# A change to a kernel

A Trainium2 kernel in raw Bass. Each change is traced through the code before it is run; then its result is given, and at the end why.

## The inputs

From the reference program:

~~~python
D_MODEL = 1024
BATCH = 1
SEQ = 256
DEPTH = 2
MEM_LEN = 256
BLK = 128
ROPE_THETA = 10000.0
EPS = 1e-6
NEG_INF = -1e30
A_HEADS = 8
A_KV_HEADS = 2
A_HEAD_DIM = 64
A_WINDOW = 128
B_HEADS = 8
B_Q_RANK = 256
B_KV_RANK = 128
B_NOPE = 64
B_ROPE = 32
B_V = 64
M_HEADS = 4
M_HEAD_DIM = 128
D_FF = 3584
N_EXPERTS = 8
TOP_K = 2
N_BRANCHES = 3
BRANCH_WIDTH = 512
IN_SIZES = (A_HEADS * A_HEAD_DIM,
            A_KV_HEADS * A_HEAD_DIM,
            A_KV_HEADS * A_HEAD_DIM,
            B_Q_RANK,
            B_KV_RANK,
            B_ROPE,
            M_HEADS * M_HEAD_DIM,
            N_BRANCHES * D_MODEL)
IN_WIDTH = 512 + 128 + 128 + 256 + 128 + 32 + 512 + 3 * 1024
kernel_name = "hybrid_gated_swa_mla_mem_moe_encoder"
_drawn_inputs = setup_inputs
def setup_inputs(seed: int = 0) -> dict:
    key = jax.random.key(seed)
    ks = jax.random.split(key, 24)
    n_dense = (DEPTH + 1) // 2
    n_moe = DEPTH // 2
    def w(k, shape, fan_in):
        return jax.random.normal(k, shape, jnp.float32) * (fan_in ** -0.5)
    def gain(k, shape):
        return 1.0 + 0.02 * jax.random.normal(k, shape, jnp.float32)
    x = jax.random.normal(ks[0], (BATCH, SEQ, D_MODEL), jnp.float32)
    mem = jax.random.normal(ks[1], (BATCH, MEM_LEN, D_MODEL), jnp.float32)
    positions = (jax.random.randint(ks[2], (BATCH, 1), 0, SEQ, dtype=jnp.int32)
                 + jnp.arange(SEQ, dtype=jnp.int32)[None, :])
    return {
        "x": x,
        "mem": mem,
        "positions": positions,
        "g_mix": gain(ks[3], (DEPTH, D_MODEL)),
        "w_in": w(ks[4], (DEPTH, D_MODEL, IN_WIDTH), D_MODEL),
        "g_q_lat": gain(ks[5], (DEPTH, B_Q_RANK)),
        "w_uq": w(ks[6], (DEPTH, B_Q_RANK, B_HEADS * (B_NOPE + B_ROPE)), B_Q_RANK),
        "g_kv_lat": gain(ks[7], (DEPTH, B_KV_RANK)),
        "w_ukv": w(ks[8], (DEPTH, B_KV_RANK, B_HEADS * (B_NOPE + B_V)), B_KV_RANK),
        "sink": 0.5 * jax.random.normal(ks[9], (DEPTH, A_HEADS), jnp.float32),
        "w_mem_kv": w(ks[10], (DEPTH, D_MODEL, 2 * M_HEADS * M_HEAD_DIM), D_MODEL),
        "w_branch": w(ks[11], (DEPTH, N_BRANCHES, BRANCH_WIDTH, D_MODEL), BRANCH_WIDTH),
        "w_out": w(ks[12], (DEPTH, D_MODEL, D_MODEL), D_MODEL),
        "g_ffn": gain(ks[13], (DEPTH, D_MODEL)),
        "w_gate_dense": w(ks[14], (n_dense, D_MODEL, D_FF), D_MODEL),
        "w_up_dense": w(ks[15], (n_dense, D_MODEL, D_FF), D_MODEL),
        "w_down_dense": w(ks[16], (n_dense, D_FF, D_MODEL), D_FF),
        "w_router": w(ks[17], (n_moe, D_MODEL, N_EXPERTS), D_MODEL),
        "w_gate_exp": w(ks[18], (n_moe, N_EXPERTS, D_MODEL, D_FF), D_MODEL),
        "w_up_exp": w(ks[19], (n_moe, N_EXPERTS, D_MODEL, D_FF), D_MODEL),
        "w_down_exp": w(ks[20], (n_moe, N_EXPERTS, D_FF, D_MODEL), D_FF),
        "g_mem": gain(ks[21], (D_MODEL,)),
        "g_final": gain(ks[22], (D_MODEL,)),
    }
def setup_inputs(seed=0):
    import zlib
    import numpy as np
    out = dict(_drawn_inputs(seed))
    spreads = {}
    factors = {'g_mix': 8.0,
     'g_q_lat': 8.0,
     'g_kv_lat': 3.746,
     'sink': 8.0,
     'g_mem': 8.0,
     'g_final': 7.991,
     'g_ffn': 3.373}
    for name, (base, spread) in spreads.items():
        noise = np.random.default_rng([zlib.crc32(name.encode()), seed]).standard_normal(out[name].shape)
        drawn = base * np.exp(spread * noise) if base else spread * noise
        out[name] = __import__('jax').numpy.asarray(drawn.astype(out[name].dtype))
    for name, factor in factors.items():
        out[name] = (out[name] * factor).astype(out[name].dtype)
    return out
~~~

## The kernel

This version passes the check below. Parts that the changes do not touch are left out, as marked.

~~~python
from contextlib import ExitStack
import concourse.bass as bass
from concourse import mybir
F32 = mybir.dt.float32
F32R = mybir.dt.float32r
I32 = mybir.dt.int32
U32 = mybir.dt.uint32
ALU = mybir.AluOpType
ACT = mybir.ActivationFunctionType
AX = mybir.AxisListType
P = 128
TOK = 256
NT = TOK // P
D = 1024
KD = D // P
DEPTH = 2
A_HEADS, A_KV, A_DIM = 8, 2, 64
B_HEADS, B_NOPE, B_ROPE, B_V = 8, 64, 32, 64
B_QK = B_NOPE + B_ROPE
Q_RANK, KV_RANK = 256, 128
M_HEADS, M_DIM = 4, 128
D_FF = 3584
FF_GROUP = 512
GROUPS = D_FF // FF_GROUP
EXPERTS = 8
SLOTS = 128
BRANCHES = 3
EPS = 1e-6
MASKED = -1e30
THETA = 10000.0
COL_QA = 0
COL_KVCQ = A_HEADS * A_DIM
COL_CKVKR = COL_KVCQ + 2 * A_KV * A_DIM + Q_RANK
COL_QM = COL_CKVKR + KV_RANK + B_ROPE
COL_GATES = COL_QM + M_HEADS * M_DIM
CHUNK = 1024
RAW = 6
DEEP = 12
SPLIT = 4
FFN_CHUNKS = 3 * GROUPS * 4
PAIR_CHUNKS = 24
assert FFN_CHUNKS % DEEP == 0 and FFN_CHUNKS % SPLIT == 0
assert PAIR_CHUNKS % RAW == 0 and PAIR_CHUNKS % SPLIT == 0
TWO_PI_HI = 6.28125
TWO_PI_MID = 0.0019350051879882812
TWO_PI_LO = 3.01991598196e-07
ROUND = 12582912.0
PI_BELOW = 3.1415925
class Tally:
    def __init__(self):
        self.count = {}
        self.events = {}
        self.body = None
    def add(self, name, key, n=1):
        self.count[name] = self.count.get(name, 0) + n
        self.events[name, key] = [self.count[name], 0, 1]
        if self.body is not None:
            self.body.append((name, key))
    def enter_loop(self):
        self.body, self.start = [], dict(self.count)
    def leave_loop(self, times):
        per = {n: c - self.start.get(n, 0) for n, c in self.count.items()}
        for name, key in self.body:
            self.events[name, key][1:] = per[name], times
        for n, c in per.items():
            self.count[n] += c * (times - 1)
        self.body = None
    def after(self, name, key, it=0):
        base, per, _ = self.events[name, key]
        return base + it * per
    def last(self, name, key):
        base, per, times = self.events[name, key]
        return base + (times - 1) * per
    def before(self, name, key, it=0):
        return self.after(name, key, it) - 1
def mixer_chunks(l):
    return ([("qa", l, c) for c in range(4)] + [("kvcq", l, c) for c in range(4)]
            + [("ckvkr", l, c) for c in range(2)] + [("qm", l, c) for c in range(4)]
            + [("uq", l, c) for c in range(2)] + [("ukv", l, 0)]
            + [("gate", l, g, c) for g in range(6) for c in range(4)]
            + [("branch", l, h, i, c) for h in range(2) for i in range(BRANCHES) for c in range(2)]
            + [("out", l, n, c) for part in range(2) for n in range(2) for c in (2 * part, 2 * part + 1)])
def group_order():
    steps = [("GU", 0)]
    for g in range(1, GROUPS):
        steps += [("GU", g), ("D", g - 1)]
    return steps + [("D", GROUPS - 1)]
def group_chunks(tag, kind, g):
    if kind == "GU":
        return [(tag, "G", g, c) for c in range(4)] + [(tag, "U", g, c) for c in range(4)]
    return [(tag, "D", g, c) for c in range(4)]
def build_tally():
    tl = Tally()
    areas, full_by, free_by, prior, latest = {}, {}, {}, {}, {}
    def psum(key, area, full=None, free=None):
        areas[key] = area
        if full is None:
            full = (f"psum_full{area}", key)
            tl.add(*full)
        if free is None:
            free = (f"psum_free{area}", key)
            tl.add(*free)
        full_by[key], free_by[key] = full, free
        prior[key], latest[area] = latest.get(area), key
    def split(key, area, full=None):
        psum(key, area, full)
        tl.add("hi_copied", key)
    tiles, experts_from = {}, [0]
    def chunks(keys):
        for key in keys:
            n = tl.count.get("chunk", 0)
            if key[0] == "moe":
                n -= experts_from[0]
                tiles[key] = RAW + n % DEEP if n % DEEP < DEEP - RAW else (experts_from[0] + n - (DEEP - RAW)) % RAW
            else:
                tiles[key] = n % RAW
            tl.add("chunk", key)
            tl.add(f"loaded{tiles[key]}", key)
        return "chunk", keys[-1]
    def transposed(name):
        for a in range(2):
            for half in range(2):
                tl.add("hi_copied", (*name, 2 * a + half))
                tl.add("hT_split", (*name, 2 * a + half))
            psum((*name, a, "area"), a, free=("hT_split", (*name, 2 * a + 1)))
# ... lines 126 to 129 left out
    for l in range(DEPTH):
# ... lines 131 to 172 left out
        if l == 0:
            def dense_step(kind, g, tag):
                last_chunk = chunks(group_chunks(tag, kind, g))
                if kind == "GU":
                    for name in ("silu_done", "act_ready", "hi_copied", "act_split"):
                        tl.add(name, (tag, g))
                    psum((tag, "G", g), 0, ("chunk", (tag, "G", g, 3)), ("silu_done", (tag, g)))
                    psum((tag, "U", g), 1, last_chunk, ("act_ready", (tag, g)))
                return last_chunk
            dense_step("GU", 0, "dense")
            tl.enter_loop()
            for tag, kind, g in dense_pair():
# ... lines 185 to 190 left out
        else:
            psum(("router",), 2)
            tl.add("turns_ready", "turns")
            psum(("rank",), 3, free=("turns_ready", "turns"))
            psum(("zero",), 2)
            tl.add("routed", "first")
            split(("gather", "first"), 3)
            experts_from[0] = tl.count["chunk"]
            tl.enter_loop()
            tl.add("routed", "onehot_w")
            tl.add("routed", "onehot")
            for kind, g in group_order():
                last_chunk = chunks(group_chunks("moe", kind, g))
                if kind == "GU":
                    tl.add("silu_done", ("moe", g))
                    tl.add("act_ready", ("moe", g))
                    psum(("moe", "GU", g), 0, last_chunk, ("act_ready", ("moe", g)))
                    if g == 0:
                        for t in range(NT):
                            tl.add("x_added", ("scatter", t))
                            psum(("scatter", t), (3, 2)[t], free=("x_added", ("scatter", t)))
                        split(("moe", "T", 0), 1)
                    if g == 1:
                        psum(("T_back",), 1)
                elif g + 1 < GROUPS:
                    split(("moe", "T", g + 1), 1)
                    if g + 1 == GROUPS - 1:
                        split(("gather", "next"), 3)
            tl.leave_loop(EXPERTS)
    return tl, areas, full_by, free_by, prior, tiles
def dense_pair():
    return [("pair", "GU", 1), ("pair", "D", 0), ("pair", "GU", 2), ("pair", "D", 1)]
def attention_units():
    return [("A", j) for j in range(4)] + [("B", j) for j in range(4)] + [("M", j) for j in range(2)]
def y_place(u):
    kind, j = attention_units()[u]
    return {"A": (j, 1), "B": (4 + j, 1), "M": (8 + 2 * j, 2)}[kind]
def attention_steps():
    gates = [(g, c) for g in range(6) for c in range(4)]
    n = len(attention_units())
    steps = []
    for u in range(n + 2):
        step = []
        if u < n:
            step.append(("QK", u))
        if gates:
            step.append(("gate", gates.pop(0)))
        if u >= 2:
            step.append(("PV", u - 2))
        if 1 <= u <= n:
            step.append(("T", u - 1))
        if gates:
            step.append(("gate", gates.pop(0)))
        steps.append(step)
    assert not gates
    return steps
def trunk_kernel(nc, A, inv_freq, out):
    tl, areas, full_by, free_by, prior, tiles = build_tally()
    units = attention_units()
    with ExitStack() as ctx:
        def sem(name):
            return ctx.enter_context(nc.semaphore(name))
        def sb_in(scope):
            return lambda name, shape, dt=F32: scope.enter_context(nc.sbuf_tensor(name, shape, dt))
        sb = sb_in(ctx)
        raw = [sb(f"raw{i}", [P, CHUNK]) for i in range(RAW)]
        whi = [sb(f"whi{i}", [P, CHUNK], F32R) for i in range(SPLIT)]
        wlo = [sb(f"wlo{i}", [P, CHUNK], F32R) for i in range(SPLIT)]
        x = sb("x", [P, NT, D])
        gain = sb("gain", [P, D])
# ... lines 261 to 356 left out
        earlier = sb("earlier", [P, P])
# ... lines 358 to 378 left out
        ps = [ctx.enter_context(nc.psum_tensor(f"ps{a}", [P, CHUNK], F32)) for a in range(4)]
# ... lines 380 to 385 left out
        psum_free = [sem(f"psum_free{a}") for a in range(4)]
        hi_copied = sem("hi_copied")
# ... lines 388 to 420 left out
        y_copied = sem("y_copied")
# ... lines 422 to 436 left out
        def wait_full(eng, key, it=0):
            name, event = full_by[key]
            eng.wait_ge(counters[name], tl.after(name, event, it))
        def wait_free(eng, key):
            if prior[key] is not None:
                name, event = free_by[prior[key]]
                eng.wait_ge(counters[name], tl.last(name, event))
        def wait_free_in_loop(eng, key, it):
            a = areas[key]
            eng.wait_ge(psum_free[a], tl.before(f"psum_free{a}", key, it))
        def wait_read(eng, key, it=0):
            name, event = free_by[key]
            eng.wait_ge(counters[name], tl.after(name, event, it))
        def area(key):
            return ps[areas[key]]
        def chunk_no(key, it=0):
            return tl.before("chunk", key, it)
        def slot(key):
            return tl.before("chunk", key)
        def tile(key):
            return tiles[key]
# ... lines 458 to 468 left out
        def chunk_source(key, it=0):
# ... lines 470 to 511 left out
        def chunk_view(key, tile):
            kind = key[0]
            if kind == "ckvkr":
                return tile[:, 0:4 * (KV_RANK + B_ROPE)].rearrange("p (k n) -> p k n", k=4)
            if kind == "uq":
                return tile[:, 0:B_HEADS * B_QK]
            if kind == "ukv" or key[1] == "D":
                return tile[:, :]
            return tile[:, :].rearrange("p (k n) -> p k n", k=2)
        def chunk_width(key):
            return {"ckvkr": 4 * (KV_RANK + B_ROPE), "uq": B_HEADS * B_QK}.get(key[0], CHUNK)
# ... lines 523 to 526 left out
        moe_loop = [c for kind, g in group_order() for c in group_chunks("moe", kind, g)]
        DENSE_TURNS = (GROUPS - 1) // 2
# ... lines 529 to 532 left out
            def load(key, it=0, weights_of=None):
                depth = DEEP if key[0] == "moe" else RAW
                if not isinstance(it, int) or slot(key) >= RAW:
                    sp.wait_ge(chunk_split, chunk_no(key, it) - depth + 1)
                src = chunk_source(key, it if weights_of is None else weights_of)
                sp.dma_start(chunk_view(key, raw[tile(key)]), src).then_inc(chunk_loaded[tile(key)], 16)
# ... lines 539 to 562 left out
            def load_gain(n, row):
                if n:
                    pool.wait_ge(norm_done, 2 * n)
                pool.dma_start(gain[:, :], row.partition_broadcast(P)).then_inc(gain_loaded, 16)
# ... lines 567 to 585 left out
            def rstd_of(n):
                pool.wait_ge(meansq_ready, n + 1)
                nc.gpsimd.tensor_tensor(rstd[:, :], meansq[:, :], power[:, 0:NT], ALU.pow).then_inc(rstd_ready, 1)
# ... lines 589 to 618 left out
        def _(eng):
            s = nc.scalar
            def hi_of(key, it=0):
                n = slot(key)
                w = chunk_width(key)
                loads, loads_per_turn, _ = tl.events[f"loaded{tile(key)}", key]
                eng.wait_ge(chunk_loaded[tile(key)], 16 * loads + it * (16 * loads_per_turn))
                if not isinstance(it, int) or n >= SPLIT:
                    eng.wait_ge(chunk_used, chunk_no(key, it) - SPLIT + 1)
                s.activation(whi[n % SPLIT][:, 0:w], raw[tile(key)][:, 0:w], ACT.Copy).then_inc(chunk_hi, 1)
            def copy_hi(key, dst, src, it=0):
                wait_full(eng, key, it)
                s.activation(dst, src, ACT.Copy).then_inc(hi_copied, 1)
            def copy_out(key, dst, src, it=0):
                wait_full(eng, key, it)
                a = areas[key]
                s.activation(dst, src, ACT.Copy).then_inc(psum_free[a], 1)
            def squares(src, added=None):
                for half in range(2):
                    for t in range(NT):
                        if added is not None:
                            eng.wait_ge(x_added, tl.after("x_added", added(half, t)))
                        cols = slice(512 * half, 512 * (half + 1))
                        s.activation(junk[:, t, cols], src[:, t, cols], ACT.Square,
                                     accum_out=sumsq[:, half, t:t + 1]).then_inc(sumsq_ready, 1)
            def transposed(name):
                for a in range(2):
                    wait_full(eng, (*name, a, "area"))
                    for half in range(2):
                        k = 4 * a + 2 * half
                        s.activation(hT_hi[:, k:k + 2, :].rearrange("p k n -> p (k n)"),
                                     ps[a][:, 512 * half:512 * (half + 1)], ACT.Copy).then_inc(hi_copied, 1)
# ... lines 651 to 673 left out
            for l in range(DEPTH):
                todo = mixer_chunks(l)
                done = [2 if l == 0 else 0]
                def ahead(key, more=3):
                    upto = min(len(todo), todo.index(key) + 1 + more)
                    for k in todo[done[0]:upto]:
                        hi_of(k)
                    done[0] = max(done[0], upto)
# ... lines 682 to 722 left out
                def exps(u):
                    kind, j = units[u]
                    eng.wait_ge(max_ready, l * len(units) + u + 1)
                    if kind == "A":
                        for q in range(4):
# ... lines 728 to 763 left out
                for g in range(6):
                    eng.wait_ge(psum_free[3], tl.after("psum_free3", ("gate", l, g)))
                    part = gates[:, 4 * g:4 * g + 4, :]
                    s.activation(part, part, ACT.Sigmoid).then_inc(gates_ready, 1)
# ... lines 768 to 780 left out
                if l == 0:
                    for key in dense_first[2:SPLIT]:
                        hi_of(key)
                transposed(("hT", 2 * l + 1))
                if l == 0:
                    def dense_silu(tag, g, it=0):
                        wait_full(eng, (tag, "G", g), it)
                        if tag == "pair":
                            eng.wait_ge(act_ready, tl.before("act_ready", (tag, g), it))
                        s.activation(silu[:, :, :], ps[0][:, :].rearrange("p (a n) -> p a n", a=4),
                                     ACT.Silu).then_inc(silu_done, 1)
                    def dense_hi(tag, g, pair, it=0):
                        eng.wait_ge(act_ready, tl.after("act_ready", (tag, g), it))
                        s.activation(actT_hi[pair][:, :, :], act[:, :, :], ACT.Copy).then_inc(hi_copied, 1)
                    for key in dense_first[SPLIT:7]:
                        hi_of(key)
                    dense_silu("dense", 0)
                    hi_of(dense_first[7])
                    dense_hi("dense", 0, 0)
                    with s.Fori(0, DENSE_TURNS) as it:
                        for tag, kind, g in dense_pair():
                            keys = group_chunks(tag, kind, g)
                            if kind == "GU":
                                for key in keys[0:7]:
                                    hi_of(key, it)
                                dense_silu(tag, g, it)
                                hi_of(keys[7], it)
                            else:
                                for key in keys[0:3]:
                                    hi_of(key, it)
                                dense_hi(tag, g + 1, (g + 1) % 2, it)
                                hi_of(keys[3], it)
                    for key in dense_last:
                        hi_of(key)
            eng.wait_ge(router_loaded, 16)
            s.activation(wr_hi[:, :, :], wr[:, :, :], ACT.Copy).then_inc(wr_hi_ready, 1)
            eng.wait_ge(diff_ready, 1)
            s.activation(pair_e[:, :], pair_d[:, :], ACT.Exp).then_inc(ratio_ready, 1)
            copy_hi(("gather", "first"), xg_hi[:, :, :].rearrange("p k n -> p (k n)"), ps[3][:, :])
            wait_full(eng, ("zero",))
            eng.wait_ge(turns_ready, 1)
            turns = s.value_load(turns_i[0:1, 0:1], min_val=EXPERTS, max_val=2 * EXPERTS)
            with s.Fori(0, turns) as e:
                todo_m = list(moe_loop)
                def more(n):
                    for key in todo_m[0:n]:
                        hi_of(key, e)
                    del todo_m[0:n]
                def moe_silu(g):
                    wait_full(eng, ("moe", "GU", g), e)
                    if g:
                        eng.wait_ge(act_ready, tl.after("act_ready", ("moe", g - 1), e))
                    s.activation(silu_m[:, :], ps[0][:, 0:FF_GROUP], ACT.Silu).then_inc(silu_done, 1)
                def moe_hi(g):
                    key = ("moe", "T", g)
                    wait_full(eng, key, e)
                    s.activation(actm_hi[g % 2][:, :, :], ps[1][:, 0:FF_GROUP].rearrange("p (a n) -> p a n", a=4),
                                 ACT.Copy).then_inc(hi_copied, 1)
                more(4)
                eng.wait_ge(chunk_used, chunk_no(moe_loop[0], e))
                s.activation(y_sb[:, :], ps[2][:, :], ACT.Copy).then_inc(y_copied, 1)
                more(6)
                moe_silu(0)
                moe_hi(0)
                for g in range(1, GROUPS):
                    more(8)
                    moe_silu(g)
                    more(4)
                    moe_hi(g)
                copy_hi(("gather", "next"), xg_hi[:, :, :].rearrange("p k n -> p (k n)"), ps[3][:, :], e)
                more(len(todo_m))
            eng.wait_ge(chunk_used, chunk_no(moe_loop[0], turns))
            s.activation(y_sb[:, :], ps[2][:, :], ACT.Copy).then_inc(y_copied, 1)
            for half in range(2):
                for t in range(NT):
                    eng.wait_ge(x_added, tl.after("x_added", ("scatter", t), turns))
                    cols = slice(512 * half, 512 * (half + 1))
                    s.activation(junk[:, t, cols], x[:, t, cols], ACT.Square,
                                 accum_out=sumsq[:, half, t:t + 1]).then_inc(sumsq_ready, 1)
        @block.vector
        def _(eng):
            v = nc.vector
            steps = [0]
            def step(ins):
                steps[0] += 1
                ins.then_inc(dve_step, 1)
                eng.wait_ge(dve_step, steps[0])
            def lo_of(key, it=0):
                n = slot(key)
                w = chunk_width(key)
                eng.wait_ge(chunk_hi, chunk_no(key, it) + 1)
                v.tensor_tensor(wlo[n % SPLIT][:, 0:w], raw[tile(key)][:, 0:w], whi[n % SPLIT][:, 0:w].bitcast(F32),
                                ALU.subtract).then_inc(chunk_split, 1)
            def rest(key, lo, src, hi, it=0):
                eng.wait_ge(hi_copied, tl.after("hi_copied", key, it))
                v.tensor_tensor(lo, src, hi.bitcast(F32), ALU.subtract).then_inc(psum_free[areas[key]], 1)
            def norm(n, src, dst):
                eng.wait_ge(sumsq_ready, 2 * NT * (n + 1))
                step(v.tensor_tensor(meansq[:, :], sumsq[:, 0, :], sumsq[:, 1, :], ALU.add))
                v.tensor_scalar(meansq[:, :], meansq[:, :], 1.0 / D, EPS, ALU.mult, ALU.add).then_inc(meansq_ready, 1)
                eng.wait_ge(rstd_ready, n + 1)
                eng.wait_ge(gain_loaded, 16 * (n + 1))
                for t in range(NT):
                    v.scalar_tensor_tensor(dst[:, t, :], src[:, t, :], rstd[:, t:t + 1], gain[:, :],
                                           ALU.mult, ALU.mult).then_inc(norm_done, 1)
            def transposed(name):
                for i in range(4):
                    eng.wait_ge(hi_copied, tl.after("hi_copied", (*name, i)))
                    flat = lambda w: w[:, 2 * i:2 * i + 2, :].rearrange("p k n -> p (k n)")
                    v.tensor_tensor(flat(hT_lo), ps[i // 2][:, 512 * (i % 2):512 * (i % 2 + 1)],
                                    flat(hT_hi).bitcast(F32), ALU.subtract).then_inc(hT_split, 1)
# ... lines 892 to 921 left out
            for out_i, quarter in ((0, 0.0), (1, 0.25)):
# ... lines 923 to 934 left out
                step(v.tensor_tensor(r, r, k, ALU.add))
                v.tensor_scalar(r, r, PI_BELOW, -PI_BELOW, ALU.min, ALU.max).then_inc(angles_ready, 1)
            for l in range(DEPTH):
                for key in seq[0:5]:
# ... lines 939 to 945 left out
                wait_full(eng, key)
                v.tensor_copy(vM[:, l, :, :].rearrange("p t n -> p (t n)"), area(key)[:, :]).then_inc(psum_free[3], 1)
                for key in seq[0:2]:
                    lo_of(key)
# ... lines 950 to 956 left out
            for l in range(DEPTH):
                todo = mixer_chunks(l)
                done = [2 if l == 0 else 0]
                def ahead(key, more=3):
                    upto = min(len(todo), todo.index(key) + 1 + more)
                    for k in todo[done[0]:upto]:
                        lo_of(k)
                    done[0] = max(done[0], upto)
# ... lines 965 to 1017 left out
                wait_full(eng, key)
                v.tensor_copy(vB[:, :, :].rearrange("p t n -> p (t n)"), area(key)[:, :]).then_inc(psum_free[3], 1)
                key = ("T_qb", l, 1)
                wait_full(eng, key)
                v.tensor_copy(qBT[:, 4:8, :].rearrange("p h n -> p (h n)"), area(key)[0:B_QK, :]).then_inc(psum_free[1], 1)
                def maxima(u):
                    kind, j = units[u]
                    key = ("S", l, u)
                    wait_full(eng, key)
                    if kind == "A":
                        if u >= 2:
                            wait_full(eng, ("pT", l, u - 2))
                        v.scalar_tensor_tensor(probs[:, u % 2, :, :, :].rearrange("p h t n -> p h (t n)"),
                                               area(key)[:, :].rearrange("p (h n) -> p h n", h=2), A_DIM ** -0.5,
                                               mask[:, :, :].rearrange("p t n -> p (t n)").unsqueeze(1).to_broadcast([P, 2, NT * TOK]),
                                               ALU.mult, ALU.add).then_inc(psum_free[0], 1)
                        wait_read(eng, key)
                        step(v.tensor_reduce(row_max[:, :], probs[:, u % 2, :, :, :].rearrange("p h t n -> p (h t) n"),
# ... lines 1036 to 1048 left out
                def normalise(u):
                    kind, j = units[u]
                    eng.wait_ge(exp_done, tl.after("exp_done", (l, u)))
                    if kind == "A":
                        step(v.tensor_tensor(row_sum[:, :], row_sum[:, :], sink_exp[:, :], ALU.add))
                    step(v.reciprocal(inv_sum[:, :], row_sum[:, :]))
                    tile = probs[:, u % 2, :, :, :].rearrange("p h t n -> p (h t) n")
                    v.tensor_tensor(tile, tile, inv_sum[:, :].unsqueeze(2).to_broadcast([P, 4, TOK]),
                                    ALU.mult).then_inc(probs_ready, 1)
# ... lines 1058 to 1070 left out
                for h in range(2):
                    for i in range(BRANCHES):
# ... lines 1073 to 1080 left out
                        v.tensor_tensor(dst[:, :, :], area(key)[:, :].rearrange("p (a n) -> p a n", a=4),
                                        gates[:, 4 * g:4 * g + 4, :], ALU.mult).then_inc(psum_free[areas[key]], 1)
                        wait_read(eng, key)
                        if i == 1:
# ... lines 1085 to 1107 left out
                if l == 0:
                    def product(tag, g, it=0):
                        wait_full(eng, (tag, "U", g), it)
                        eng.wait_ge(silu_done, tl.after("silu_done", (tag, g), it))
                        v.tensor_tensor(act[:, :, :], ps[1][:, :].rearrange("p (a n) -> p a n", a=4), silu[:, :, :],
                                        ALU.mult).then_inc(act_ready, 1)
                    def act_rest(tag, g, pair, it=0):
                        eng.wait_ge(hi_copied, tl.after("hi_copied", (tag, g), it))
                        v.tensor_tensor(actT_lo[pair][:, :, :], act[:, :, :], actT_hi[pair][:, :, :].bitcast(F32),
                                        ALU.subtract).then_inc(act_split, 1)
# ... lines 1118 to 1121 left out
                    with v.Fori(0, DENSE_TURNS) as it:
                        for tag, kind, g in dense_pair():
# ... lines 1124 to 1127 left out
                            else:
                                for key in keys[0:3]:
                                    lo_of(key, it)
                                eng.wait_ge(act_split, tl.before("act_split", (tag, g + 1), it))
                                product(tag, g + 1, it)
                                act_rest(tag, g + 1, (g + 1) % 2, it)
# ... lines 1134 to 1142 left out
            eng.wait_ge(routing_constants, 7)
            v.tensor_copy(logits[:, :, :], ps[2][:, :].rearrange("p (t n) -> p t n", t=NT)[:, :, 0:EXPERTS]).then_inc(psum_free[2], 1)
            wait_read(eng, ("router",))
            for t in range(NT):
                step(v.max(top8[:, t, :], logits[:, t, :]))
                step(v.max_index(top_i[:, t, :], top8[:, t, :], logits[:, t, :]))
            step(v.tensor_copy(top_f[:, :, :], top_i[:, :, :]))
# ... lines 1150 to 1163 left out
            for t in range(NT):
                step(v.tensor_scalar(logits[:, t, :], ps[3][:, EXPERTS * t:EXPERTS * (t + 1)], 1.0, None, ALU.add))
                step(v.tensor_tensor(logits[:, t, :], logits[:, t, :], routed[:, t, :], ALU.mult))
                for turn in range(2):
                    part = route[:, EXPERTS * turn:EXPERTS * (turn + 1), :]
                    step(v.tensor_scalar(part[:, :, t], logits[:, t, :], float(1 + SLOTS * turn), None, ALU.subtract))
                    step(v.tensor_copy(part[:, :, 2 + t], route_w[:, t, :]))
            step(v.tensor_reduce(most[:, :], ps[3][:, NT * EXPERTS:(NT + 1) * EXPERTS], AX.X, ALU.max))
            step(v.tensor_scalar(turns_f[:, :], most[:, :], SLOTS + 0.5, float(EXPERTS), ALU.is_gt, ALU.mult))
            step(v.tensor_scalar(turns_f[:, :], turns_f[:, :], float(EXPERTS), None, ALU.add))
            v.tensor_copy(turns_i[:, :], turns_f[:, :]).then_inc(turns_ready, 1)
            eng.wait_ge(turns_ready, 1)
            turns = v.value_load(turns_i[0:1, 0:1], min_val=EXPERTS, max_val=2 * EXPERTS)
            def slots_of(e, tile_, name, dst, weights):
                v.tensor_copy(tile_[:, :], route[:, bass.ds(e, 1), :].rearrange("p a b -> p (a b)")).then_inc(picked, 1)
                eng.wait_ge(picked, name)
                for t in range(NT):
                    if weights:
                        ins = v.tensor_scalar(dst[:, t, :], iotaS[:, :], tile_[:, t:t + 1], tile_[:, 2 + t:3 + t],
                                              ALU.is_equal, ALU.mult)
                    else:
                        ins = v.tensor_scalar(dst[:, t, :], iotaS[:, :], tile_[:, t:t + 1], None, ALU.is_equal)
                ins.then_inc(routed_sem, 1)
            step(v.tensor_copy(cur_next[:, :], route[:, 0, :]))
            for t in range(NT):
                ins = v.tensor_scalar(onehot[:, t, :], iotaS[:, :], cur_next[:, t:t + 1], None, ALU.is_equal)
            ins.then_inc(routed_sem, 1)
            rest(("gather", "first"), xg_lo[:, :, :].rearrange("p k n -> p (k n)"), ps[3][:, :],
                 xg_hi[:, :, :].rearrange("p k n -> p (k n)"))
            def add_scattered(e):
                for t in range(NT):
                    key = ("scatter", t)
                    wait_full(eng, key, e)
                    v.tensor_tensor(x[:, t, :], area(key)[:, :], x[:, t, :], ALU.add).then_inc(x_added, 1)
            with v.Fori(0, turns) as e:
                todo_m = list(moe_loop)
                def more(n):
                    for key in todo_m[0:n]:
                        lo_of(key, e)
                    del todo_m[0:n]
                def moe_product(g):
                    eng.wait_ge(silu_done, tl.after("silu_done", ("moe", g), e))
                    if g:
                        wait_full(eng, ("moe", "T", g - 1), e)
                    v.tensor_tensor(act_m[:, :], ps[0][:, FF_GROUP:], silu_m[:, :], ALU.mult).then_inc(act_ready, 1)
                def moe_rest(g):
                    rest(("moe", "T", g), actm_lo[g % 2][:, :, :],
                         ps[1][:, 0:FF_GROUP].rearrange("p (a n) -> p a n", a=4), actm_hi[g % 2][:, :, :], e)
                more(10)
                moe_product(0)
                add_scattered(e)
                moe_rest(0)
                slots_of(e, cur, e * 2 + 1, onehot_w, True)
                slots_of(e + 1, cur_next, e * 2 + 2, onehot, False)
                for g in range(1, GROUPS):
                    more(8)
                    moe_product(g)
                    if g == 1:
                        wait_full(eng, ("T_back",), e)
                        v.tensor_copy(back[:, :], ps[1][:, 0:TOK]).then_inc(psum_free[1], 1)
                    more(4)
                    moe_rest(g)
                rest(("gather", "next"), xg_lo[:, :, :].rearrange("p k n -> p (k n)"), ps[3][:, :],
                     xg_hi[:, :, :].rearrange("p k n -> p (k n)"), e)
                more(len(todo_m))
            add_scattered(turns)
            norm(5, x, normed)
        @block.tensor
        def _(pe):
            mm = nc.tensor.matmul
            def three(o, w_hi, w_lo, a_hi, a_lo, start, stop, stationary):
                for i, (w, a) in enumerate(((w_hi, a_hi), (w_hi, a_lo), (w_lo, a_hi))):
                    lhsT, rhs = (w, a) if stationary else (a, w)
                    ins = mm(o, lhsT, rhs, start=start and i == 0, stop=stop and i == 2, skip_group_check=True)
                return ins
            def wait_chunk(key, it=0):
                pe.wait_ge(chunk_split, chunk_no(key, it) + 1)
                n = slot(key) % SPLIT
                return whi[n], wlo[n]
            def stationary_chunk(key, a_hi, a_lo, out, first, last, it=0):
                hi, lo = wait_chunk(key, it)
                for kk in range(2):
                    for j in range(4):
                        w = slice(512 * kk + P * j, 512 * kk + P * (j + 1))
                        ins = three(out[:, TOK * j:TOK * (j + 1)], hi[:, w], lo[:, w], a_hi(kk), a_lo(kk),
                                    first and kk == 0 and j % 2 == 0, last and kk == 1, True)
                return ins
            def moving_chunk(key, a_hi, a_lo, outs, blocks, width, first, last, it=0):
                hi, lo = wait_chunk(key, it)
                for kk in range(blocks):
                    w = slice(width * kk, width * (kk + 1))
                    for t, o in enumerate(outs):
                        ins = three(o, hi[:, w], lo[:, w], a_hi(kk, t), a_lo(kk, t),
                                    first and kk == 0, last and kk == blocks - 1, False)
                return ins
            def used(ins):
                ins.then_inc(chunk_used, 1)
            def h_at(k):
                return lambda kk: hT_hi[:, k + kk, :], lambda kk: hT_lo[:, k + kk, :]
            def h_tile(k):
                return (lambda kk, t: hT_hi[:, k + kk, P * t:P * (t + 1)],
                        lambda kk, t: hT_lo[:, k + kk, P * t:P * (t + 1)])
            def banks(key, width):
                return [area(key)[:, 512 * t:512 * t + width] for t in range(NT)]
            def transposes(name, n):
                for a in range(2):
                    wait_free(pe, (*name, a, "area"))
                for t in range(NT):
                    pe.wait_ge(norm_done, NT * n + t + 1)
                    for a in range(2):
                        for k in range(4):
                            c = TOK * k + P * t
                            ins = nc.tensor.transpose(ps[a][:, c:c + P],
                                                      normed[:, t, P * (4 * a + k):P * (4 * a + k + 1)], ident[:, :])
                        if t == NT - 1:
                            ins.then_inc(psum_full[a], 1)
            def wait_piece(name, i):
                pe.wait_ge(hT_split, tl.after("hT_split", (*name, i)))
            def stationary_section(keys, full_key, act_of, name=None):
                wait_free(pe, full_key)
                for i, key in enumerate(keys):
                    if name is not None:
                        wait_piece(name, i)
                    used(stationary_chunk(key, *act_of(i), area(full_key), i == 0, i == len(keys) - 1))
            def moving_section(keys, full_key, width, blocks, act_of, name=None):
                wait_free(pe, full_key)
                for i, key in enumerate(keys):
                    if name is not None:
                        wait_piece(name, i)
                    used(moving_chunk(key, *act_of(i), banks(full_key, width), blocks, width, i == 0, i == len(keys) - 1))
# ... lines 1294 to 1298 left out
            for l in range(DEPTH):
# ... lines 1300 to 1390 left out
                def turn(u):
                    key = ("pT", l, u)
                    pe.wait_ge(probs_ready, l * len(units) + u + 1)
                    wait_free(pe, key)
                    for h in range(2):
                        for kt in range(NT):
                            for t in range(NT):
                                c = TOK * (NT * h + kt) + P * t
                                ins = nc.tensor.transpose(area(key)[:, c:c + P], probs[:, u % 2, h, t, P * kt:P * (kt + 1)], ident[:, :])
                    ins.then_inc(psum_full[1], 1)
# ... lines 1401 to 1430 left out
                for h in range(2):
                    for i in range(BRANCHES):
                        wait_read(pe, ("oT", l, len(units) - 1))
                        stationary_section([("branch", l, h, i, c) for c in range(2)], ("branch", l, h, i),
                                           lambda c: (lambda kk: y_hi[:, 4 * i + 2 * c + kk, :],
# ... lines 1436 to 1446 left out
                if l == 0:
# ... lines 1448 to 1453 left out
                    def up(tag, g, it=0):
                        for which, a, freed, name in (("G", 0, silu_done, "silu_done"), ("U", 1, act_ready, "act_ready")):
                            if tag == "dense":
                                wait_free(pe, (tag, which, g))
                            else:
                                pe.wait_ge(freed, tl.before(name, (tag, g), it))
                            for c in range(4):
                                if tag == "dense":
                                    wait_piece(("hT", 1), c)
                                used(stationary_chunk((tag, which, g, c), *h_at(2 * c), ps[a], c == 0, c == 3, it))
                    def down(tag, g, pair, splits, it=0):
                        pe.wait_ge(act_split, splits)
                        for j in range(4):
                            hi, lo = wait_chunk((tag, "D", g, j), it)
                            for t in range(NT):
                                for half in range(2):
                                    w = slice(512 * half, 512 * (half + 1))
                                    ins = three(ps[2 + t][:, w], hi[:, w], lo[:, w],
                                                actT_hi[pair][:, j, P * t:P * (t + 1)], actT_lo[pair][:, j, P * t:P * (t + 1)],
                                                False, g == "last" and j == 3, False)
                            used(ins)
# ... lines 1475 to 1500 left out
            ins.then_inc(psum_full[2], 1)
            def gather():
                for k in range(KD):
                    for t in range(NT):
                        ins = mm(ps[3][:, SLOTS * k:SLOTS * (k + 1)], normed[:, t, P * k:P * (k + 1)], onehot[:, t, :],
                                 start=t == 0, stop=t == NT - 1)
                ins.then_inc(psum_full[3], 1)
            def scatter(e):
                pe.wait_ge(y_copied, e + 1)
                for t in range(NT):
                    for half in range(2):
                        w = slice(512 * half, 512 * (half + 1))
                        ins = mm(area(("scatter", t))[:, w], back[:, P * t:P * (t + 1)], y_sb[:, w], start=True, stop=True)
                    ins.then_inc(psum_full[areas["scatter", t]], 1)
            pe.wait_ge(turns_ready, 1)
            pe.wait_ge(routed_sem, 1)
            gather()
            turns = nc.tensor.value_load(turns_i[0:1, 0:1], min_val=EXPERTS, max_val=2 * EXPERTS)
            with nc.tensor.Fori(0, turns) as e:
                pe.wait_ge(psum_free[3], tl.before("psum_free3", ("gather", "next"), e))
                def transposed_act(g):
                    key = ("moe", "T", g)
                    pe.wait_ge(act_ready, tl.after("act_ready", ("moe", g), e))
                    wait_free_in_loop(pe, key, e)
                    for j in range(4):
                        ins = nc.tensor.transpose(ps[1][:, P * j:P * (j + 1)], act_m[:, P * j:P * (j + 1)], ident[:, :])
                    ins.then_inc(psum_full[1], 1)
                for kind, g in group_order():
                    if kind == "GU":
                        if g:
                            pe.wait_ge(act_ready, tl.after("act_ready", ("moe", g - 1), e))
                        for which in "GU":
                            o = ps[0][:, 0:FF_GROUP] if which == "G" else ps[0][:, FF_GROUP:]
                            for c in range(4):
# ... lines 1535 to 1541 left out
                            pe.wait_ge(routed_sem, tl.after("routed", "onehot_w", e))
                            wait_free_in_loop(pe, ("T_back",), e)
                            for t in range(NT):
                                ins = nc.tensor.transpose(ps[1][:, P * t:P * (t + 1)], onehot_w[:, t, :], ident[:, :])
                            ins.then_inc(psum_full[1], 1)
                    else:
                        wait_read(pe, ("moe", "T", g), e)
                        if g == 0:
                            pe.wait_ge(x_added, tl.after("x_added", ("scatter", 1), e))
                        for j in range(4):
                            hi, lo = wait_chunk(("moe", "D", g, j), e)
                            for half in range(2):
                                w = slice(512 * half, 512 * (half + 1))
                                ins = three(ps[2][:, w], hi[:, w], lo[:, w], actm_hi[g % 2][:, j, :],
                                            actm_lo[g % 2][:, j, :], g == 0 and j == 0, g == GROUPS - 1 and j == 3, False)
                            used(ins)
                        if g + 1 < GROUPS:
                            transposed_act(g + 1)
                        if g + 2 == GROUPS:
                            pe.wait_ge(routed_sem, tl.after("routed", "onehot", e))
                            gather()
            scatter(turns)
INPUTS = ["x", "mem", "positions", "g_mix", "w_in", "g_q_lat", "w_uq", "g_kv_lat", "w_ukv", "sink", "w_mem_kv",
          "w_branch", "w_out", "g_ffn", "w_gate_dense", "w_up_dense", "w_down_dense", "w_router", "w_gate_exp",
          "w_up_exp", "w_down_exp", "g_mem", "g_final"]
def kernel(**inputs):
    import numpy as np
    import concourse.bacc as bacc
    from concourse.bass_utils import run_bass_kernel_spmd
    nc = bacc.Bacc("TRN2", target_bir_lowering=False, num_devices=1)
    arrays, args = {}, {}
    freqs = []
    for dim in (A_DIM, B_ROPE):
        exponent = -np.arange(dim // 2, dtype=np.float32) * np.float32(2.0 / dim)
        freqs.append(np.power(np.float64(THETA), exponent.astype(np.float64)).astype(np.float32))
    arrays["inv_freq"] = np.concatenate(freqs)
    for name in INPUTS:
        arrays["in_" + name] = np.ascontiguousarray(inputs[name])
    for name, a in arrays.items():
        args[name] = nc.dram_tensor(name, a.shape, mybir.dt.from_np(a.dtype), kind="ExternalInput").ap()
    out = nc.dram_tensor("out", (1, TOK, D), F32, kind="ExternalOutput").ap()
    trunk_kernel(nc, {n: args["in_" + n] for n in INPUTS}, args["inv_freq"], out)
    r = run_bass_kernel_spmd(nc, [arrays], core_ids=[0])
    return r.results[0]["out"]
~~~

## The check

Each version is built for the chip and then run in the instruction-level simulator with its race detector on. The run must end, and the outputs must be finite and agree with the reference within bounds. A version can fail by a data race, a semaphore race, a deadlock, NaN or inf, wrong values, a read of memory that it has not written, or a refusal by the build. The simulator fills memory that was never written with NaN and refuses most reads of bytes that still belong to an earlier tile. The race detector takes semaphore waits and drains, with what follows from them, as order. Queue order serves between TensorE's matmuls and transposes, except in the row-tile case below; on another engine it does not order a compute instruction's write after an earlier compute instruction's read, whatever the distance. It also counts as data races, when nothing orders them, two engines on one PSUM bank and 32-partition quadrant, reads included; two matmuls from different row tiles of one tiling mode into one bank and quadrant; and two Pool instructions in which different Q7 cores both read or both write the same 16 partitions, the cores being counted from each operand's start partition. A wait on an engine's compute instruction covers its earlier compute instructions. Most reads of SBUF or PSUM bytes last written under another tensor's name are refused, padding included.

## Change 1, to the kernel above

~~~diff
--- before.py
+++ after.py
@@ -220,6 +220,13 @@
     return tl, areas, full_by, free_by, prior, tiles
 def dense_pair():
     return [("pair", "GU", 1), ("pair", "D", 0), ("pair", "GU", 2), ("pair", "D", 1)]
+def before_silu(g):
+    return order_index("GU", g) + 8 + SPLIT - 1
+def before_split(g):
+    return order_index("GU", 0) + 8 + SPLIT if g == 0 else order_index("D", g - 1) + 4 + SPLIT - 1
+def order_index(kind, g):
+    steps = group_order()
+    return sum(8 if k == "GU" else 4 for k, _ in steps[:steps.index((kind, g))])
 def attention_units():
     return [("A", j) for j in range(4)] + [("B", j) for j in range(4)] + [("M", j) for j in range(2)]
 def y_place(u):
@@ -821,11 +828,11 @@
             eng.wait_ge(turns_ready, 1)
             turns = s.value_load(turns_i[0:1, 0:1], min_val=EXPERTS, max_val=2 * EXPERTS)
             with s.Fori(0, turns) as e:
-                todo_m = list(moe_loop)
-                def more(n):
-                    for key in todo_m[0:n]:
+                done_m = [0]
+                def upto(n):
+                    for key in moe_loop[done_m[0]:n]:
                         hi_of(key, e)
-                    del todo_m[0:n]
+                    done_m[0] = max(done_m[0], n)
                 def moe_silu(g):
                     wait_full(eng, ("moe", "GU", g), e)
                     if g:
@@ -836,19 +843,20 @@
                     wait_full(eng, key, e)
                     s.activation(actm_hi[g % 2][:, :, :], ps[1][:, 0:FF_GROUP].rearrange("p (a n) -> p a n", a=4),
                                  ACT.Copy).then_inc(hi_copied, 1)
-                more(4)
+                upto(4)
                 eng.wait_ge(chunk_used, chunk_no(moe_loop[0], e))
                 s.activation(y_sb[:, :], ps[2][:, :], ACT.Copy).then_inc(y_copied, 1)
-                more(6)
+                upto(before_silu(0))
                 moe_silu(0)
+                upto(before_split(0))
                 moe_hi(0)
                 for g in range(1, GROUPS):
-                    more(8)
+                    upto(before_silu(g))
                     moe_silu(g)
-                    more(4)
+                    upto(before_split(g))
                     moe_hi(g)
+                upto(FFN_CHUNKS)
                 copy_hi(("gather", "next"), xg_hi[:, :, :].rearrange("p k n -> p (k n)"), ps[3][:, :], e)
-                more(len(todo_m))
             eng.wait_ge(chunk_used, chunk_no(moe_loop[0], turns))
             s.activation(y_sb[:, :], ps[2][:, :], ACT.Copy).then_inc(y_copied, 1)
             for half in range(2):
@@ -1196,11 +1204,11 @@
                     wait_full(eng, key, e)
                     v.tensor_tensor(x[:, t, :], area(key)[:, :], x[:, t, :], ALU.add).then_inc(x_added, 1)
             with v.Fori(0, turns) as e:
-                todo_m = list(moe_loop)
-                def more(n):
-                    for key in todo_m[0:n]:
+                done_m = [0]
+                def upto(n):
+                    for key in moe_loop[done_m[0]:n]:
                         lo_of(key, e)
-                    del todo_m[0:n]
+                    done_m[0] = max(done_m[0], n)
                 def moe_product(g):
                     eng.wait_ge(silu_done, tl.after("silu_done", ("moe", g), e))
                     if g:
@@ -1209,23 +1217,26 @@
                 def moe_rest(g):
                     rest(("moe", "T", g), actm_lo[g % 2][:, :, :],
                          ps[1][:, 0:FF_GROUP].rearrange("p (a n) -> p a n", a=4), actm_hi[g % 2][:, :, :], e)
-                more(10)
+                upto(before_silu(0))
                 moe_product(0)
+                upto(before_split(0))
                 add_scattered(e)
                 moe_rest(0)
+                upto(before_split(0) + 2)
                 slots_of(e, cur, e * 2 + 1, onehot_w, True)
+                upto(before_split(0) + 4)
                 slots_of(e + 1, cur_next, e * 2 + 2, onehot, False)
                 for g in range(1, GROUPS):
-                    more(8)
+                    upto(before_silu(g))
                     moe_product(g)
                     if g == 1:
                         wait_full(eng, ("T_back",), e)
                         v.tensor_copy(back[:, :], ps[1][:, 0:TOK]).then_inc(psum_free[1], 1)
-                    more(4)
+                    upto(before_split(g))
                     moe_rest(g)
+                upto(FFN_CHUNKS)
                 rest(("gather", "next"), xg_lo[:, :, :].rearrange("p k n -> p (k n)"), ps[3][:, :],
                      xg_hi[:, :, :].rearrange("p k n -> p (k n)"), e)
-                more(len(todo_m))
             add_scattered(turns)
             norm(5, x, normed)
         @block.tensor
~~~

### Trace

1. The diff, hunk by hunk.
 - New module functions `before_silu`, `before_split` and `order_index` return chunk counts.
 - ScalarE expert loop: `more(n)` becomes `upto(n)`. This moves `hi_of` calls (raw, whi, `chunk_loaded`, `chunk_used`, `chunk_hi`) around `moe_silu`, `moe_hi` and the "next" gather copy.
 - VectorE expert loop: the same for `lo_of` (raw, whi, wlo, `chunk_hi`, `chunk_split`) around `moe_product`, `add_scattered`, `moe_rest`, the two `slots_of` calls, the T_back copy and the final `rest`.
 - No buffer, PSUM area or semaphore is added.

2. Numbers. `group_order()` gives GU0, GU1, D0, GU2, D1, ..., GU6, D5, D6. Chunk indices are GU0 0-7, GU1 8-15, D0 16-19, GU2 20-27, D1 28-31, ..., GU6 68-75, D5 76-79, D6 80-83. For g≥1, GUg starts at 12g-4 and D(g-1) at 12g+4. So `before_silu` is 11 for g=0 and 12g+7 otherwise (19, 31, ..., 79). `before_split` is 12 for g=0 and 12g+11 otherwise (23, 35, ..., 83). `FFN_CHUNKS` is 3·7·4 = 84, which is `len(moe_loop)`. The targets 11, 12, 14, 16, 19, 23, ... never fall, so each engine issues every chunk once and in order. The Fori body is traced once with `done_m` starting at 0.

3. Do the names resolve? `order_index` is defined below its callers, but it is called only when the kernel is built. `upto` is also a local integer inside `ahead`, in that function's own scope. Nothing clashes.

4. The rule for progress: `hi_of(n)` waits for `chunk_used` of chunk n-4, `lo_of(n)` waits for `chunk_hi` of n, and TensorE waits for `chunk_split` of n. Does running one chunk further ahead make ScalarE wait for a TensorE chunk that itself needs the later silu? For g=0, `upto(11)` ends with chunk 10, which needs chunk 6 used. `moe_silu(0)` needs chunk 7 used, and VectorE splits through 10 before `moe_product(0)`. TensorE can therefore finish chunk 7 and the silu proceeds.

5. After silu(0), `upto(12)` asks for chunk 11, hence chunk 7 used, which the silu wait already implied. VectorE runs `moe_product(0)`, then `lo_of(11)`, and neither needs `moe_hi(0)`. `moe_hi(0)` waits for T0, which needs `act_ready(0)`, already signalled. The TensorE lines that place the scatter and the first transpose are left out in part. The tally puts scatter before T0; scatter waits `y_copied`, which ScalarE gives after `upto(4)`. No cycle is visible.

6. Could the new `upto(14)` and `upto(16)` around the slot work stall VectorE? Chunk 13 needs chunk 9 used and chunk 15 needs chunk 11 used. ScalarE reaches these after `moe_hi(0)`. VectorE has split 0-11 before `moe_rest(0)`, so TensorE can use 8-11 with only `act_ready(0)` needed besides. The T_back transposes, which wait `onehot_w`, sit after the two GU loops, that is after chunk 15. Chunks 9 and 11 therefore do not depend on the slot work still to come.

7. g=1. `upto(19)` ends at chunk 18 and needs 14 used. TensorE uses 14 once split, and VectorE split it in `upto(16)`. `moe_silu(1)` needs 15 used and `act_ready(0)`. ScalarE's `upto(23)` ends at chunk 22 and needs 18 used, in D0. Here TensorE must pass T_back (`onehot_w` done, `psum_free1` from `moe_rest(0)` done), the scatter adds (done) and splits of 16-18. VectorE's `upto(19)` covers exactly chunk 18. Then `moe_hi(1)` needs T1, behind chunk 19. `lo_of(19)` is in VectorE's `upto(23)`, before `moe_rest(1)`, and the T_back copy comes before it, which frees area 1 for T1. The margin is tight but complete.

8. Middle, g=3. `upto(43)`: chunk 42 needs 38 used; GU3 is 32-39, and silu needs 39. `upto(47)`: chunk 46 needs 42 used in D2, which is split by VectorE's `upto(43)`, while D2's wait on T2 was met by `moe_rest(2)`. T3 follows chunk 43, split in `upto(47)`. The pattern holds.

9. g=6. `upto(79)`: chunk 78 needs 74 used, within GU6 68-75. `upto(83)`: chunk 82 needs 78 used, split in `upto(79)`. T6 follows chunk 79, split in `upto(83)`. Then `upto(84)` on both engines: chunk 83 needs 79 used, already implied by T6 full. The gather copy now comes after it. Does D6 wait for that copy? D6 waits only for T6 read (`moe_rest(6)`) and its splits, and gather was issued before D6. TensorE waits for `psum_free3` of the gather only at the next turn's start, and nothing in chunk 83 waits for that.

10. Do counts still match? `hi_copied` keeps T0...T6, gather; `psum_free1` keeps T0, T_back, T1...T6; `routed_sem` keeps onehot_w, onehot; `picked` is e*2+1 then e*2+2. The moved chunk work increments only `chunk_hi` and `chunk_split`, still in chunk order. So no wait reads a different event.

11. Weight buffers. Slot n%4 of whi is rewritten after chunk n-4 was used; TensorE had waited for that chunk's split, so VectorE's whi read is also ordered. wlo is rewritten after `chunk_hi`, which carries the same `chunk_used` wait. A raw tile is reloaded after `chunk_split` of n-12, and that split follows both reads. These waits travel with each call, so the move leaves them whole. Loading chunk n needs only split n-12, well behind every point above.

12. Activations and routing. silu_m is overwritten after `act_ready(g-1)`, act_m after T(g-1) full, and actm slots after T(g) full, which follows D(g-2) on TensorE. xg_hi is written after the gather's full count, behind GU6's reads on TensorE; MATMULs complete in program order (the Trainium skill, TensorE page), so that count covers them. The onehot write follows `hi_copied` for T0, behind the previous turn's gather. onehot_w likewise follows the previous T_back. cur and cur_next reads of the previous turn are covered through `routed_sem`, TensorE and back. The `picked` wait still closes each copy before its use.

13. PSUM banks. Silu and product read area 0 after the full count, and TensorE rewrites it after `act_ready`. The later gather copy reads area 3 alone, since the next writer, the next turn's scatter, lies behind the `psum_free3` wait. D6 writes area 2, not area 3.

14. Weighing. No fault was found. The riskiest new dependency is the extra chunk ahead before `moe_hi(g)`: chunk 12g+10 needs 12g+6 used, closed by VectorE's `upto(before_silu(g))`, which splits 12g+6 before `moe_product(g)`. The riskiest moved access is the area-3 copy after `upto(FFN_CHUNKS)`, closed by `pe.wait_ge(psum_free[3], tl.before("psum_free3", ("gather", "next"), e))`. The forecast is a pass, with the partly hidden TensorE lines the remaining doubt.

Verdict before the run: it passes the check (chance of passing: 94 in 100).

### Result

The version failed with a data race.

~~~text
PsumBankConflict: PSUM bank conflict (core 0): PE WRITE(ps3) and the earlier DVE READ(ps3) both use PSUM bank 6, partitions 0-31, and nothing orders them: the earlier instruction is DVE instruction #1472 and engine PE is only synchronized with DVE instructions through #1471.
Prior Instruction I-4954 : DVE TensorTensor wait:S[hi_copied]>=R[DVE_tmp_4951] out=[dt.float32r@xg_lo_set:[[1024, 128], [1, 1024]]] in=[dt.float32@ps3_set:[[1024, 128], [1, 1024]], dt.float32@xg_hi_set:[[1024, 128], [1, 1024]]] op=AluOpType.subtract  update:S[psum_free3]++1
Current Instruction I-10452 :  PE Matmult wait:S[y_copied]>=R[PE_tmp_10449] out=[dt.float32@ps3_set:[[1024, 128], [1, 512]]] in=[dt.float32@y_sb_set:[[1024, 128], [1, 512]], dt.float32@back_set:[[256, 128], [1, 128]]] start_tensor_calc=True stop_tensor_calc=True tile_size=(128, 128) tile_position=(0, 0) 
~~~

## Trying a fix

The message sets TensorE's write I-10452, the `scatter` matmul waiting on `y_copied`, against VectorE's earlier read I-4954, the `rest` of `("gather", "next")`; PE is synchronized with DVE only through #1471, one short of #1472. Inside the loop the next turn's `psum_free[3]` wait closes area 3, but `scatter(turns)` after it has no such wait. Its `y_copied` follows chunk 83's use, hence chunk 83's split. `more(len(todo_m))` made that split after `rest`; VectorE's `upto(FFN_CHUNKS)` now makes it before, so the chain ends just short of the read. A repair must order the last `rest` before the final scatter. The loop's wait with `turns` does so and keeps the new chunk order. Area 2 needs none: `y_copied` itself follows its read.

~~~diff
--- before.py
+++ after.py
@@ -1572,4 +1572,5 @@
                             pe.wait_ge(routed_sem, tl.after("routed", "onehot", e))
                             gather()
+            pe.wait_ge(psum_free[3], tl.before("psum_free3", ("gather", "next"), turns))
             scatter(turns)
 INPUTS = ["x", "mem", "positions", "g_mix", "w_in", "g_q_lat", "w_uq", "g_kv_lat", "w_ukv", "sink", "w_mem_kv",
~~~

Each turn adds one to `psum_free3`, so `tl.before` at `turns` is the count after the last turn's `rest`. That `rest` follows `hi_copied`, so ScalarE's read of area 3 is covered too. It needs only the last gather, issued before D6, so no cycle arises. The risks are the count taken with the register `turns`, which `chunk_no` already uses, and a second fault in the tail. Both look small. Chance of passing: 95 in 100.

The patched version passed the check.

The run confirms that the added wait removes the conflict and that nothing else in the tail fails the check; the patched version was not run on a chip. It cures the fault, giving up only the last `rest`'s overlap with the final scatter. The forecast's "It needs only the last gather" is false: that `rest` also follows both engines' chunk 83 work, which needs chunk 79 used. No cycle follows.

## Why change 1 failed

A wait at the head of a loop does not order what the last turn does after that wait before the code that follows the loop. Before the change VectorE's calls covered 10 + 6·12 = 82 chunks ahead of `rest`, and TensorE's wait for the split of chunk 83 ordered the area-3 read by accident.

By the Trainium skill's PSUM page, a TensorE write meeting a VectorE read on one bank and quadrant raises `PSUM_COLLISION` (status 1004) and can spoil the read. Nothing excludes that overlap on a chip, although the last `xg_lo` feeds no later matmul.

The trace in hindsight. Step 13 went wrong: "the next writer, the next turn's scatter, lies behind the `psum_free3` wait". That holds for every turn except the last, whose next writer is `scatter(turns)` outside `Fori`. Tracing its `pe.wait_ge(y_copied, e + 1)` leads to ScalarE and `chunk_used`, and in the failing version never past the last `rest`.

Step 9 noticed that TensorE waits for `psum_free3` "only at the next turn's start", but asked only about deadlock. Step 14 then named this very access as closed by the loop-head wait; the patched version repeats that wait after the loop.

Step 10 checked that no wait's count changed. It did not ask which instructions each wait covered. Step 11 likewise followed only the buffers the chunk calls themselves touch. The chunk targets in step 2 recount correctly.

To carry over. When a read moves, in a loop body, behind the last instruction of its engine that the next writer of the same PSUM area or buffer waits on, directly or through other engines, list every later writer, including the one after the loop, and find for each a wait or a chain of waits that now covers the read.
